# Early key projection for the second head pair in a spare PSUM bank, with the forget-gate cumulative sum moved to a VectorE scan

A Trainium2 kernel in raw Bass, reviewed for correctness before it was run.

## The reference

~~~python
import math
import jax, jax.numpy as jnp
from jax import lax
import numpy as np
D_MODEL = 1024
BATCH = 1
SEQ = 512
DEPTH = 2
N_A = DEPTH // 2
N_B = DEPTH - N_A
N_HEADS = 16
HEAD_DIM = D_MODEL // N_HEADS
D_FF = 4 * D_MODEL
CONV_W = 3
Q_BLOCK = 128
N_MOD = 6
EPS = 1e-6
kernel_name = "yoco_shortconv_fox_adaln_trunk"
def rms_norm(x, g):
    xf = x.astype(jnp.float32)
    y = xf * lax.rsqrt(jnp.mean(xf * xf, axis=-1, keepdims=True) + EPS)
    return y.astype(x.dtype) * g
def modulate(h, shift, scale):
    return h * (1 + scale[:, None, :]) + shift[:, None, :]
def short_conv_mixer(h, w_in, conv_w, w_out):
    d = h.shape[-1]
    u = h @ w_in
    b_g, c_g, xv = jnp.split(u, 3, axis=-1)
    z = c_g * xv
    zc = lax.conv_general_dilated(
        z, conv_w[:, None, :],
        window_strides=(1,), padding=[(CONV_W - 1, 0)],
        dimension_numbers=("NWC", "WIO", "NWC"),
        feature_group_count=d)
    return (b_g * zc) @ w_out
def squared_relu_mlp(h, w1, w2):
    a = jax.nn.relu(h @ w1)
    return (a * a) @ w2
def shared_kv(x, kv_norm_g, w_kv, k_norm_g, w_f, b_f):
    b, s, d = x.shape
    h = rms_norm(x, kv_norm_g)
    k, v = jnp.split(h @ w_kv, 2, axis=-1)
    k = rms_norm(k.reshape(b, s, N_HEADS, HEAD_DIM), k_norm_g)
    v = v.reshape(b, s, N_HEADS, HEAD_DIM)
    log_f = jax.nn.log_sigmoid((h @ w_f + b_f).astype(jnp.float32))
    F = jnp.cumsum(log_f, axis=1)
    return k, v, jnp.transpose(F, (0, 2, 1))
def fox_mixer(h, q_w, q_norm_g, o_w, k, v, F):
    b, s, d = h.shape
    nblk = s // Q_BLOCK
    q = rms_norm((h @ q_w).reshape(b, s, N_HEADS, HEAD_DIM), q_norm_g)
    q_blocks = q.reshape(b, nblk, Q_BLOCK, N_HEADS, HEAD_DIM).transpose(1, 0, 2, 3, 4)
    F_blocks = F.reshape(b, N_HEADS, nblk, Q_BLOCK).transpose(2, 0, 1, 3)
    offsets = jnp.arange(nblk, dtype=jnp.int32) * Q_BLOCK
    key_pos = jnp.arange(s, dtype=jnp.int32)
    scale = 1.0 / math.sqrt(HEAD_DIM)
    def one_block(args):
        qb, Fq, off = args
        logits = jnp.einsum("bqhd,bkhd->bhqk", qb, k).astype(jnp.float32) * scale
        logits = logits + (Fq[..., :, None] - F[..., None, :])
        q_pos = off + jnp.arange(Q_BLOCK, dtype=jnp.int32)
        causal = key_pos[None, :] <= q_pos[:, None]
        logits = jnp.where(causal[None, None], logits, -1e30)
        p = jax.nn.softmax(logits, axis=-1)
        return jnp.einsum("bhqk,bkhd->bqhd", p.astype(v.dtype), v)
    out = lax.map(one_block, (q_blocks, F_blocks, offsets))
    out = out.transpose(1, 0, 2, 3, 4).reshape(b, s, d)
    return out @ o_w
def setup_inputs(seed: int = 0) -> dict:
    key = jax.random.key(seed)
    ks = jax.random.split(key, 24)
    D, H, hd, FF = D_MODEL, N_HEADS, HEAD_DIM, D_FF
    nrm = lambda k, shape, s: jax.random.normal(k, shape, jnp.float32) * s
    gain = lambda k, shape: 1.0 + 0.05 * jax.random.normal(k, shape, jnp.float32)
    return {
        "x": nrm(ks[0], (BATCH, SEQ, D), 1.0),
        "c": nrm(ks[1], (BATCH, D), 1.0),
        "ada_w": nrm(ks[2], (DEPTH, D, N_MOD * D), 0.5 * D ** -0.5),
        "ada_b": nrm(ks[3], (DEPTH, N_MOD * D), 0.1),
        "norm_mix_g": gain(ks[4], (DEPTH, D)),
        "norm_mlp_g": gain(ks[5], (DEPTH, D)),
        "sc_w_in": nrm(ks[6], (N_A, D, 3 * D), D ** -0.5),
        "sc_conv": nrm(ks[7], (N_A, CONV_W, D), CONV_W ** -0.5),
        "sc_w_out": nrm(ks[8], (N_A, D, D), D ** -0.5),
        "kv_norm_g": gain(ks[9], (D,)),
        "w_kv": nrm(ks[10], (D, 2 * D), D ** -0.5),
        "k_norm_g": gain(ks[11], (hd,)),
        "w_f": nrm(ks[12], (D, H), 0.5 * D ** -0.5),
        "b_f": jax.random.uniform(ks[13], (H,), jnp.float32, 1.0, 6.0),
        "q_w": nrm(ks[14], (N_B, D, D), D ** -0.5),
        "q_norm_g": gain(ks[15], (N_B, hd)),
        "o_w": nrm(ks[16], (N_B, D, D), D ** -0.5),
        "mlp_w1": nrm(ks[17], (DEPTH, D, FF), D ** -0.5),
        "mlp_w2": nrm(ks[18], (DEPTH, FF, D), FF ** -0.5),
    }
def reference(x, c, ada_w, ada_b, norm_mix_g, norm_mlp_g, sc_w_in, sc_conv, sc_w_out,
              kv_norm_g, w_kv, k_norm_g, w_f, b_f, q_w, q_norm_g, o_w, mlp_w1, mlp_w2):
    c_act = jax.nn.silu(c)
    k = v = F = None
    for l in range(DEPTH):
        mod = c_act @ ada_w[l] + ada_b[l]
        sh_m, sc_m, g_m, sh_f, sc_f, g_f = jnp.split(mod, N_MOD, axis=-1)
        h = modulate(rms_norm(x, norm_mix_g[l]), sh_m, sc_m)
        if l < N_A:
            y = short_conv_mixer(h, sc_w_in[l], sc_conv[l], sc_w_out[l])
        else:
            i = l - N_A
            y = fox_mixer(h, q_w[i], q_norm_g[i], o_w[i], k, v, F)
        x = x + g_m[:, None, :] * y
        h = modulate(rms_norm(x, norm_mlp_g[l]), sh_f, sc_f)
        x = x + g_f[:, None, :] * squared_relu_mlp(h, mlp_w1[l], mlp_w2[l])
        if l == N_A - 1:
            k, v, F = shared_kv(x, kv_norm_g, w_kv, k_norm_g, w_f, b_f)
    return x
_drawn_inputs = setup_inputs
def setup_inputs(seed=0):
    import zlib
    import numpy as np
    out = dict(_drawn_inputs(seed))
    spreads = {}
    factors = {'kv_norm_g': 8.0, 'k_norm_g': 8.0, 'w_f': 8.0, 'q_norm_g': 8.0}
    for name, (base, spread) in spreads.items():
        noise = np.random.default_rng([zlib.crc32(name.encode()), seed]).standard_normal(out[name].shape)
        drawn = base * np.exp(spread * noise) if base else spread * noise
        out[name] = __import__('jax').numpy.asarray(drawn.astype(out[name].dtype))
    for name, factor in factors.items():
        out[name] = (out[name] * factor).astype(out[name].dtype)
    return out
~~~

## The kernel before

This version passed the check below.

Parts that the change does not touch are left out, as marked.

~~~python
from contextlib import ExitStack
import concourse.bass as bass
from concourse import mybir
F32 = mybir.dt.float32
F32R = mybir.dt.float32r
BF16 = mybir.dt.bfloat16
ALU = mybir.AluOpType
ACT = mybir.ActivationFunctionType
AX_X = mybir.AxisListType.X
P = 128
D = 1024
T = 512
KT = D // P
TT = T // P
FF = 4 * D
CH = FF // D
HEADS = 16
HD = D // HEADS
CONV = 3
NMOD = 6
EPS = 1e-6
MASKED = -1e30
WIN = 0
WOUT = WIN + 3 * KT
MLP0 = WOUT + KT
KVQ = MLP0 + 2 * CH * KT
OUT = KVQ + 3 * KT
MLP1 = OUT + KT
BLOCKS = MLP1 + 2 * CH * KT
GROUP = 4
KVQ_ORDER = [("k", 0), ("v", 0), ("q", 0)] + [(kind, j) for j in range(1, KT) for kind in "qkv"]
BLOCK_OF = {name: KVQ + n for n, name in enumerate(KVQ_ORDER)}
NORM_ORDER = [name for name in KVQ_ORDER if name[0] != "v"]
NORM_OF = {name: n for n, name in enumerate(NORM_ORDER)}
KVQ_BANK = {"q": 0, "k": 1, "v": 2}
MISC = 3
R_C, R_MIX, R_MLP, R_CONV, R_KV, R_KN, R_QN = 0, 8, 24, 40, 64, 72, 73
ROWS = 74
P_OFF = [P * (qt * (qt + 1) // 2) for qt in range(TT)]
P_COLS = P * TT * (TT + 1) // 2
LOGITS_AT = {0: (4, 0), 1: (4, 2 * P), 2: (5, 0), 3: (6, 0)}
Q_TILES = (3, 2, 1, 0)
PT_AT = {0: 1, 1: 5, 3: 8, 2: 9}
PT_BLOCKS = 11
def yoco_trunk(nc, x_in, c_in, ada_w, ada_b, norm_mix_g, norm_mlp_g, sc_w_in, sc_conv, sc_w_out,
               kv_norm_g, w_kv, k_norm_g, w_f, b_f, q_w, q_norm_g, o_w, mlp_w1, mlp_w2, out):
    top = [-(-nc.sbuf_base // 64) * 64]
# ... lines 48 to 58 left out
    def region(nbytes):
        offset = top[0]
        top[0] += nbytes
        return offset
    def stacked(offset, specs):
        made = []
        for name, shape, dt in specs:
# ... lines 66 to 79 left out
        ("v_hi", [P, TT, P], F32R), ("v_lo", [P, TT, P], F32R),
        ("pt_hi", [P, PT_BLOCKS, P], F32R), ("pt_lo", [P, PT_BLOCKS, P], F32R),
        ("probs", [P, P_COLS], F32),
        ("qa_hi", [P, T], F32R), ("qa_lo", [P, T], F32R),
        ("qb_hi", [P, T], F32R), ("qb_lo", [P, T], F32R)])
    q_pad = [(qa_hi, qa_lo), (qb_hi, qb_lo)]
    o_hi, o_lo = stacked(region_o, [("o_hi", act3, F32R), ("o_lo", act3, F32R)])
    z, ada_acc, ada_raw = stacked(region_kv, [
        ("z", [P, KT, T + CONV - 1], F32), ("ada_acc", [P, NMOD * D], F32),
        ("ada_raw", [P, 2, 2 * D], F32)])
    x_rows, = stacked(region_kv, [("x_rows", [P, TT, D], F32)])
    y_rows, = stacked(region_kv, [("y_rows", [P, KT, TT, P], F32)])
    wf_hi, wf_lo, wf_raw, fg_u, fg_l, fg_a, fg_b, fg_p = stacked(region_o, [
        ("wf_hi", [P, KT, P], F32R), ("wf_lo", [P, KT, P], F32R), ("wf_raw", [P, KT, HEADS], F32),
        ("fg_u", [HEADS, T], F32), ("fg_l", [HEADS, T], F32),
        ("fg_a", [HEADS, T // 2 + T], F32), ("fg_b", [HEADS, T // 2 + T], F32),
        ("fg_p", [HEADS, T], BF16)])
    raw = new("raw", [P, 2, KT, 2 * P], F32)
    w_hi = new("w_hi", [P, 2, KT, P], F32R)
    w_lo = new("w_lo", [P, 2, KT, P], F32R)
    rms = new("rms", [P, T], F32)
    ssum = new("ssum", [P, T], F32)
    ta = new("ta", [P, 2, T], F32)
    tb = new("tb", [P, 2, T], F32)
    tc = new("tc", [P, 2, T], F32)
    ty = new("ty", [P, 2, T], F32)
    tv = new("tv", [P, T], F32)
    ident = new("ident", [P, P], F32)
# ... lines 108 to 127 left out
    assert top[0] <= nc.sbuf_usable_end, top[0]
    def mcol(layer, part, j):
        k = (layer * NMOD + part) * KT
        return mod[:, k + j:k + j + 1] if isinstance(j, int) else mod[:, bass.ds(j + k, 1)]
# ... lines 132 to 137 left out
    with ExitStack() as ctx:
        bank = [ctx.enter_context(nc.psum_tensor(f"bank{i}", [P, T], F32)) for i in range(8)]
        def sem(name):
            return ctx.enter_context(nc.semaphore(name))
# ... lines 142 to 191 left out
        normed = sem("normed")
        v_copied = sem("v_copied")
        k_hi_ok = sem("k_hi_ok")
        k_ok = sem("k_ok")
        v_turned = sem("v_turned")
        v_hi_ok = sem("v_hi_ok")
        v_ok = sem("v_ok")
        wf_hi_ok = sem("wf_hi_ok")
        wf_ok = sem("wf_ok")
        wf_zero = sem("wf_zero")
        fg_pe = sem("fg_pe")
        fg_act = sem("fg_act")
        fg_ok = sem("fg_ok")
        pads_ok = sem("pads_ok")
        qp_hi = sem("qp_hi")
        qp_ok = sem("qp_ok")
        s_ok = sem("s_ok")
        max_ok = sem("max_ok")
        exp_ok = sem("exp_ok")
        p_ok = sem("p_ok")
        t_ok = sem("t_ok")
        pt_hi_ok = sem("pt_hi_ok")
        pt_ok = sem("pt_ok")
        pv_ok = sem("pv_ok")
        o_hi_ok = sem("o_hi_ok")
# ... lines 217 to 223 left out
        HALF = [slice(0, T // 2), slice(T // 2, T)]
        ALL = slice(0, T)
        SQ = [0, KT, 2 * KT - 1, 3 * KT - 2]
        def norm_no(n, half):
            return 2 * n - 1 + half if n else 0
        ADA_ORDER = [0, 2, 1, 3] + list(range(4, 2 * NMOD * KT // 4))
        ADA_HALF, ADA_GATE, ADA_MLP, ADA_GATE2, ADA_L1, ADA_ALL = 2, 4, 6, 10, 12, 24
        M_HALF, M_MIX0, M_MLP0, M_MIX1, M_MLP1 = 1, 2, 3, 4, 5
        C_IDENT, C_EPS, C_ONES, C_IDENT_B, C_MASK, C_HEAD, C_PICK, C_NEG_F = 1, 2, 3, 4, 5, 7, 8, 9
        @block.sync
        def _(sp):
            def rows(first, src):
                sp.dma_start(rows_a[first:first + src.shape[0], :], src).then_inc(rows_in, 16)
            rows(R_C, c_in.rearrange("a (k p) -> (a k) p", p=P))
            rows(R_MIX, norm_mix_g.rearrange("l (k p) -> (l k) p", p=P))
# ... lines 239 to 255 left out
            for half in range(2):
                for k in range(KT):
                    if half:
                        sp.wait_ge(ada_used, k + 1)
                    src = ada_w[0, k * P:(k + 1) * P, 0:2 * D].rearrange("p (a b c) -> p a b c", a=2, b=2)
                    sp.dma_start(ada_first[:, k, :, :], src[:, :, half, :]).then_inc(ada_in[k], 16)
                load_pair(half, c_g, half)
            def pairs(first, n, source):
# ... lines 264 to 299 left out
        def _(pool):
# ... lines 301 to 349 left out
            for i, (layer, k, c0, n) in enumerate(todo):
# ... lines 351 to 353 left out
                if i:
                    pool.wait_ge(ada_pool, i)
                pool.wait_ge(ada_more[i % 2], 16 * (i // 2 + 1))
                acc, part_raw = ada_acc[:, c0:c0 + n], ada_raw[:, i % 2, 0:n]
                link(pool.tensor_tensor(part_raw, part_raw, c_act[:, k:k + 1].to_broadcast([P, n]), ALU.mult))
                pool.tensor_tensor(acc, acc, part_raw, ALU.add).then_inc(ada_pool, 1)
                if i + 2 < len(todo):
                    load(i + 2)
            pool.wait_ge(ada_turned, ADA_ALL)
            pool.dma_start(wf_raw[:], w_f.rearrange("(k p) h -> p k h", p=P)).then_inc(wf_loaded, 16)
            after(pool.memset(wf_hi[:].bitcast(F32), 0.0), wf_zero)
            after(pool.memset(wf_lo[:].bitcast(F32), 0.0), wf_zero)
            link(pool.memset(fg_a[:, 0:T // 2], 0.0))
            link(pool.memset(fg_b[:, 0:T // 2], 0.0))
            for half in range(2):
                other = slice((1 - half) * HD, (2 - half) * HD)
                for t in q_pad[half]:
                    after(pool.memset(t[other, :].bitcast(F32), 0.0), pads_ok)
            after(pool.memset(pt_hi[:, 0, :].bitcast(F32), 0.0), pads_ok)
            after(pool.memset(pt_lo[:, 0, :].bitcast(F32), 0.0), pads_ok)
            half = T // 2
            pool.wait_ge(fg_act, 2)
            link(pool.tensor_scalar(fg_u[:], fg_u[:], 0.0, None, ALU.min))
            link(pool.tensor_tensor(fg_a[:, half:], fg_l[:], fg_u[:], ALU.subtract))
            src, dst, shift = fg_a, fg_b, 1
            while shift < T:
                add = pool.tensor_tensor(dst[:, half:], src[:, half:],
                                         src[:, half - shift:half + T - shift], ALU.add)
                link(add)
                src, dst, shift = dst, src, 2 * shift
            f = src[:, half:]
            link(pool.tensor_copy(neg_f[0:HEADS, :], f))
            link(pool.tensor_tensor(fg_u[:], f, neg_f[0:HEADS, :], ALU.subtract))
            link(pool.tensor_copy(neg_f[32:32 + HEADS, :], fg_u[:]))
            link(pool.tensor_copy(fg_p[:], fg_u[:]))
            pool.tensor_tensor(neg_f[64:64 + HEADS, :], fg_u[:], fg_p[:], ALU.subtract).then_inc(fg_ok, 1)
        @block.tensor
        def _(pe):
            mm, turn = nc.tensor.matmul, nc.tensor.transpose
            def products(out, weights_hi, weights_lo, hi, lo, k, cols=ALL):
                mm(out[:, cols], weights_hi, hi[:, k, cols], start=(k == 0), stop=False)
                mm(out[:, cols], weights_hi, lo[:, k, cols], start=False, stop=False)
                return mm(out[:, cols], weights_lo, hi[:, k, cols], start=False, stop=(k == KT - 1))
            def part_of(b, s, out, hi, lo, tiles, ready=None, cols=ALL):
                pe.wait_ge(lo_ok, b + 1)
                for k in tiles:
# ... lines 400 to 402 left out
                return last
            def dense(g, jj, hi, lo, ready=None, between=None):
                if not isinstance(g, int) or g > 0:
                    pe.wait_ge(bank_free, 4 * g + jj - 3)
# ... lines 407 to 411 left out
                else:
                    last = part_of(b, s, out, hi, lo, range(KT), ready)
                last.then_inc(pe_done, 1)
            def layer(first, n, hi, lo, ready):
                with pe.Fori(0, n) as i:
                    for jj in range(GROUP):
                        dense(i + first, jj, hi, lo, ready if jj == 0 else None)
            def norm_sum(n, half):
# ... lines 420 to 422 left out
                pe.wait_ge(sq_half, norm_no(n, half))
                mm(out, ones[:], tb[:, 1, cols], start=False, stop=True).then_inc(norm_pe, 1)
            def last_block(b, hi, lo, n):
                pe.wait_ge(bank_free, b - 3)
                part_of(b, b % 2, bank[3], hi, lo, range(KT), cols=HALF[0]).then_inc(half_done, 1)
                part_of(b, b % 2, bank[7], hi, lo, range(0, 5), cols=HALF[1])
                norm_sum(n, 0)
                part_of(b, b % 2, bank[7], hi, lo, range(5, KT), cols=HALF[1]).then_inc(pe_done, 1)
                norm_sum(n, 1)
            def first_pair(base, targets):
                def step(which, half, k):
# ... lines 434 to 438 left out
                    if half and k == KT - 1:
                        last.then_inc(done, 1)
                for half, lag in ((0, KT), (1, 3)):
                    for k in range(KT + lag):
                        if k < KT:
                            step(0, half, k)
                        if k >= lag:
                            step(1, half, k - lag)
            def block_target(b, out):
                return out, lambda k: w_hi[:, b % 2, k, :], lambda k: w_lo[:, b % 2, k, :], pe_done, (lo_ok, b + 1)
            def ada_turn(first, last):
# ... lines 450 to 479 left out
            pe.wait_ge(x_ok, KT)
            first_h = lambda k: pe.wait_ge(h_ok, H_MIX0 + k + 1)
            for jj in range(2):
                part_of(jj, jj, bank[jj], h_hi, h_lo, range(0, KT // 2), first_h if jj == 0 else None)
            pe.wait_ge(ada_used, 2 * KT)
            ada_turn(ADA_HALF, ADA_GATE)
            for jj in range(2):
                part_of(jj, jj, bank[jj], h_hi, h_lo, range(KT // 2, KT), first_h if jj == 0 else None).then_inc(pe_done, 1)
            for jj in range(2, GROUP):
                dense(0, jj, h_hi, h_lo)
# ... lines 490 to 492 left out
            for jj in range(GROUP):
                dense(WOUT // GROUP, jj, g_hi, g_lo, (lambda k: pe.wait_ge(g_ok, G_CONV + k + 1)) if jj == 0 else None)
            pe.wait_ge(ada_pool, 3 * KT)
            ada_turn(ADA_MLP, ADA_GATE2)
# ... lines 497 to 500 left out
            def mlp(first, h_base, g_base, final):
                def up(c):
                    layer(first // GROUP + 4 * c, 2, h_hi, h_lo, None)
                def down_ready(c):
                    return lambda k: pe.wait_ge(g_ok, g_base + KT * c + k + 1)
                g = first // GROUP
                pe.wait_ge(bank_free, first - 2)
# ... lines 508 to 532 left out
                    v.then_inc(y_turned, 1)
                return go
            pe.wait_ge(ada_pool, 4 * KT)
            pe.wait_ge(bank_free, MLP0)
            ada_turn(ADA_GATE2, ADA_L1)
            mlp(MLP0, H_MLP0, G_MLP0, False)
            pe.wait_ge(ada_red, ADA_ALL)
            last_block(KVQ - 1, g_hi, g_lo, 2)
            EARLY, LATE = range(0, KT // 2), range(KT // 2, KT)
            def kvq(kind, j, tiles, ready=None):
                b = BLOCK_OF[kind, j]
                hi, lo = (g_hi, g_lo) if kind == "q" else (h_hi, h_lo)
                last = part_of(b, b % 2, bank[KVQ_BANK[kind]], hi, lo, tiles, ready)
                if tiles[-1] == KT - 1:
                    last.then_inc(pe_done, 1)
            def head_sum(kind, j):
                pe.wait_ge(hn_sq, NORM_OF[kind, j] + 1)
                mm(bank[MISC][:], ones_head[:], tb[:, 0 if kind == "q" else 1, :], start=True,
                   stop=True).then_inc(hn_pe, 1)
            def v_turn(j):
                pe.wait_ge(v_copied, j + 1)
                for t in range(TT):
                    v = turn(bank[MISC][:, t * P:(t + 1) * P], tb[:, 0, t * P:(t + 1) * P], ident[:])
                v.then_inc(v_turned, 1)
            def logits(h):
# ... lines 558 to 583 left out
            def output(h):
# ... lines 585 to 588 left out
                def prob_t(t, kt):
                    return (t[:, PT_AT[kt]:PT_AT[kt] + TT - kt, :] if kt < 3
                            else t[:, 0:PT_AT[3] + 1:PT_AT[3], :])
                def add(v, kt, t, first=False, end=False):
                    return mm(bank[7][:, min(kt, 2) * P:T], v[:, kt, :], prob_t(t, kt),
                              start=first, stop=end, skip_group_check=True)
                add(v_hi, 0, pt_hi, first=True)
                for kt in range(1, TT):
                    add(v_hi, kt, pt_hi)
                    add(v_hi, kt, pt_lo)
                    add(v_lo, kt, pt_hi)
                add(v_hi, 0, pt_lo)
                last = add(v_lo, 0, pt_hi, end=True)
                last.then_inc(pv_ok, 1)
            pe.wait_ge(consts, C_NEG_F)
            pe.wait_ge(bank_free, KVQ - 2)
            first_pair(H_KV, [(bank[6], lambda k: wf_hi[:, k, :], lambda k: wf_lo[:, k, :], fg_pe, (wf_ok, 1)),
                              block_target(KVQ, bank[KVQ_BANK["k"]])])
            pe.wait_ge(bank_free, KVQ)
            kvq("v", 0, EARLY)
            head_sum("k", 0)
            kvq("v", 0, LATE)
            kvq("q", 0, EARLY, lambda k: pe.wait_ge(h_ok, H_Q + k + 1))
            pe.wait_ge(hn_v, 1)
            v_turn(0)
            kvq("q", 0, LATE, lambda k: pe.wait_ge(h_ok, H_Q + k + 1))
            pe.wait_ge(v_ok, 1)
            head_sum("q", 0)
            pe.wait_ge(fg_ok, 1)
            pe.wait_ge(pads_ok, 6)
            for i in range(KT):
                nxt = i + 1
                logits(2 * i)
                if i:
                    output(2 * i - 1)
                    pe.wait_ge(hn_v, NORM_OF["k", i] + 1)
                    v_turn(i)
                if nxt < KT:
                    pe.wait_ge(normed, 2 * nxt)
                    pe.wait_ge(v_copied, nxt)
                    kvq("q", nxt, range(0, 6))
                turn_probs(2 * i)
                if nxt < KT:
                    kvq("q", nxt, range(6, KT))
                    kvq("k", nxt, range(0, 2))
                    pe.wait_ge(v_ok, nxt)
                    pe.wait_ge(hn_v, NORM_OF["q", nxt])
                    head_sum("q", nxt)
                    kvq("k", nxt, range(2, KT))
                logits(2 * i + 1)
                if nxt < KT:
                    pe.wait_ge(hn_v, NORM_OF["k", nxt])
                    head_sum("k", nxt)
                output(2 * i)
                if nxt < KT:
                    kvq("v", nxt, range(0, 3))
                turn_probs(2 * i + 1)
                if nxt < KT:
                    kvq("v", nxt, range(3, KT))
            output(HEADS - 1)
            pe.wait_ge(bank_free, OUT)
            pe.wait_ge(v_ok, KT)
            for j in range(KT - 1):
                dense(OUT // GROUP + j // GROUP, j % GROUP, o_hi, o_lo,
                      (lambda k: pe.wait_ge(o_ok, 2 * k + 2)) if j == 0 else None)
            last_block(OUT + KT - 1, o_hi, o_lo, 3)
            mlp(MLP1, H_MLP1, G_MLP1, True)
            y_turn(KT - 1)()
        @block.scalar
        def _(act):
# ... lines 659 to 664 left out
            def split(g, jj):
                g, jj = g + jj // GROUP, jj % GROUP
                s, pair = jj % 2, jj // 2
                if isinstance(g, int) and 4 * g + jj in BLOCK_OF.values() and s:
                    act.wait_ge(half_in[pair], 16 * (g - KVQ // 4) + 16)
                else:
                    act.wait_ge(raw_in[pair], 16 * g + 16)
                if not isinstance(g, int) or 4 * g + jj >= 2:
                    act.wait_ge(pe_done, 4 * g + jj - 1)
                go(w_hi[:, s, :, :], raw[:, pair, :, s * P:(s + 1) * P], ACT.Copy).then_inc(hi_ok, 1)
            def groups(first, n, step, written_out=False):
                if written_out:
# ... lines 677 to 682 left out
            def square_tile(m, j, s):
                if not isinstance(m, int) or m >= 2:
                    act.wait_ge(ss_ok, m - 1)
                go(tb[:, s, :], tile3(x, j), ACT.Square).then_inc(sq_ok, 1)
            def norm_root(n, half, cols):
                if n:
# ... lines 689 to 694 left out
                go(tc[:, 0, cols], sums, ACT.Identity, bias=eps_col[:], scale=1.0 / D).then_inc(norm_v, 1)
            def h_tile(m, j, hi, shift, cols=ALL):
                act.wait_ge(hs_ok, m + 1)
                if shift is None:
                    go(hi[:, j, cols], hs_slot(j, cols), ACT.Copy).then_inc(hh_ok, 1)
                else:
                    go(hi[:, j, cols], hs_slot(j, cols), ACT.Identity, bias=shift).then_inc(hh_ok, 1)
            def last_square(n, half, b):
                if half == 0:
# ... lines 704 to 764 left out
            def into_stream(first, n):
                for j in range(KT - 1):
                    step_proj(SQ[n])(first // GROUP + j // GROUP, j % GROUP, j)
                if n == 2:
                    act.wait_ge(wf_loaded, 16)
                    act.wait_ge(wf_zero, 2)
                    go(wf_hi[:, :, 0:HEADS], wf_raw[:], ACT.Copy).then_inc(wf_hi_ok, 1)
            into_stream(WOUT, 1)
            act.wait_ge(mod_ok, M_MLP0)
            norm_in_halves(1, WOUT + KT - 1, H_MLP0, lambda j: mcol(0, 3, j))
            def mlp(first, g_base, final):
                def step_up(c):
                    def step(g, jj, j):
# ... lines 778 to 782 left out
                        act.wait_ge(bank_free, 4 * g + jj + 1)
                        go(tile3(g_hi, j), ta[:, jj % 2, :], ACT.Square).then_inc(g_hi_ok, 1)
                    return step
                def step_down(g, jj, j):
# ... lines 787 to 792 left out
                def y_tile(j):
                    act.wait_ge(y_turned, j + 1)
                    go(y_rows[:, j, :, :], bank[4 + j % 2][:].rearrange("p (t f) -> p t f", f=P),
                       ACT.Copy).then_inc(y_ok, 1)
                g0 = first // GROUP
                with act.Fori(0, CH - 1) as c:
# ... lines 799 to 810 left out
            def forget_gate():
                act.wait_ge(fg_pe, 1)
                go(fg_u[:], bank[6][0:HEADS, :], ACT.Identity, bias=bf_col[:]).then_inc(fg_act, 1)
                link(go(fg_l[:], bank[6][0:HEADS, :], ACT.Abs, bias=bf_col[:]))
                link(go(fg_l[:], fg_l[:], ACT.Exp, scale=-1.0))
                go(fg_l[:], fg_l[:], ACT.Ln, bias=ones[0:HEADS, 0:1]).then_inc(fg_act, 1)
            def after_block(kind, j):
                b = BLOCK_OF[kind, j] + 2
                split(b // GROUP, b % GROUP)
            def head_square(kind, j):
                act.wait_ge(pe_done, BLOCK_OF[kind, j] + 1)
                if kind == "q":
                    act.wait_ge(v_turned, max(j, 1))
                elif j:
                    act.wait_ge(hn_pe, NORM_OF["k", j - 1] + 1)
                go(tb[:, 0 if kind == "q" else 1, :], bank[KVQ_BANK[kind]][:], ACT.Square).then_inc(hn_sq, 1)
            def head_root(kind, j):
                act.wait_ge(hn_pe, NORM_OF[kind, j] + 1)
                if kind == "q":
                    if j:
                        act.wait_ge(qp_ok, 2 * j)
                elif j:
                    act.wait_ge(k_ok, j)
                v, y = (tc[:, 0, :], ty[:, 0, :]) if kind == "q" else (tv[:], ty[:, 1, :])
                link(go(y, bank[MISC][:], ACT.Ln, bias=eps_col[:], scale=1.0 / HD))
                go(y, y, ACT.Exp, scale=-0.5).then_inc(hn_y, 1)
                go(v, bank[MISC][:], ACT.Identity, bias=eps_col[:], scale=1.0 / HD).then_inc(hn_v, 1)
            def k_high(j):
                act.wait_ge(normed, NORM_OF["k", j] + 1)
                if j:
                    act.wait_ge(s_ok, 2 * TT * j)
                go(k_hi[:], ty[:, 1, :], ACT.Copy).then_inc(k_hi_ok, 1)
            def v_copy(j):
                act.wait_ge(pe_done, BLOCK_OF["v", j] + 1)
                if j:
                    act.wait_ge(hn_pe, NORM_OF["q", j] + 1)
                go(tb[:, 0, :], bank[KVQ_BANK["v"]][:], ACT.Copy).then_inc(v_copied, 1)
            def v_high(j):
                act.wait_ge(v_turned, j + 1)
                if j:
                    act.wait_ge(pv_ok, 2 * j)
                go(v_hi[:], bank[MISC][:].rearrange("p (t f) -> p t f", f=P), ACT.Copy).then_inc(v_hi_ok, 1)
            def q_high(h):
                half = h % 2
                own = slice(half * HD, (half + 1) * HD)
                act.wait_ge(normed, NORM_OF["q", h // 2] + 1)
                if h >= 2:
                    act.wait_ge(s_ok, TT * (h - 1))
                go(q_pad[half][0][own, :], ty[own, 0, :], ACT.Copy).then_inc(qp_hi, 1)
            def exponentials(h):
                for i, qt in enumerate(Q_TILES):
# ... lines 862 to 870 left out
            def probs_high(h):
                for i in range(3):
# ... lines 873 to 876 left out
                    go(pt_hi[:, first:first + n, :],
                       bank[4 + i][:, 0:n * P].rearrange("p (b c) -> p b c", c=P),
                       ACT.Copy).then_inc(pt_hi_ok, 1)
            def out_high(h):
                own = slice((h % 2) * HD, (h % 2 + 1) * HD)
                act.wait_ge(pv_ok, h + 1)
                go(o_hi[own, h // 2, :], bank[7][own, :], ACT.Copy).then_inc(o_hi_ok, 1)
            act.wait_ge(norm_pe, norm_no(2, 1))
            act.wait_ge(mod_ok, M_MIX1)
            def query_input(first, last):
                for j in range(first, last):
                    h_tile(H_Q + j, j, g_hi, mcol(1, 0, j))
            head_square("k", 0)
            after_block("k", 0)
            forget_gate()
            query_input(0, KT // 2)
            head_root("k", 0)
            k_high(0)
            v_copy(0)
            after_block("v", 0)
            query_input(KT // 2, KT)
            v_high(0)
            head_square("q", 0)
            after_block("q", 0)
            head_root("q", 0)
            q_high(0)
            q_high(1)
            for i in range(KT):
                nxt = i + 1
                exponentials(2 * i)
                if i:
                    out_high(2 * i - 1)
                    v_high(i)
                    after_block("v", i)
                probs_high(2 * i)
                if nxt < KT:
                    head_square("q", nxt)
                    after_block("q", nxt)
                    head_root("q", nxt)
                    head_square("k", nxt)
                exponentials(2 * i + 1)
                if nxt < KT:
                    head_root("k", nxt)
                out_high(2 * i)
                if nxt < KT:
                    q_high(2 * nxt)
                probs_high(2 * i + 1)
                if nxt < KT:
                    k_high(nxt)
                    after_block("k", nxt)
                    q_high(2 * nxt + 1)
                    v_copy(nxt)
            out_high(HEADS - 1)
            into_stream(OUT, 3)
            norm_in_halves(3, OUT + KT - 1, H_MLP1, lambda j: mcol(1, 3, j))
            mlp(MLP1, G_MLP1, True)
        @block.vector
        def _(dve):
            steps = [0]
            tt, stt, ts = nc.vector.tensor_tensor, nc.vector.scalar_tensor_tensor, nc.vector.tensor_scalar
            def link(ins):
                steps[0] += 1
                ins.then_inc(vec_step, 1)
                dve.wait_ge(vec_step, steps[0])
            def split(g, jj):
# ... lines 942 to 944 left out
                tt(w_lo[:, s, :, :], raw[:, pair, :, s * P:(s + 1) * P], w_hi[:, s, :, :],
                   ALU.subtract).then_inc(lo_ok, 1)
            def groups(first, n, step, written_out=False, j0=0):
                if written_out:
# ... lines 949 to 954 left out
            def add_square(m, s):
                dve.wait_ge(sq_ok, m + 1)
                dve.wait_ge(ss_ok, m)
                tt(ssum[:], ssum[:], tb[:, s, :], ALU.add).then_inc(ss_ok, 1)
            def refine_start(dst, y):
                link(stt(out=dst, in0=y, scalar=-0.5, in1=y, op0=ALU.mult, op1=ALU.mult))
            def refine_end(dst, v, y):
                link(tt(dst, dst, v, ALU.mult))
                link(stt(out=dst, in0=dst, scalar=1.5, in1=y, op0=ALU.add, op1=ALU.mult))
# ... lines 964 to 968 left out
            def scaled(m, j, gain, cols=ALL):
                if m >= 4:
                    dve.wait_ge(h_ok, m - 3)
                stt(out=hs_slot(j, cols), in0=x[:, j, cols], scalar=gain(j), in1=rms[:, cols], op0=ALU.mult,
                    op1=ALU.mult).then_inc(hs_ok, 1)
            def h_low(m, j, shift, hi, lo, cols=ALL):
                dve.wait_ge(hh_ok, m + 1)
                if shift is None:
                    tt(lo[:, j, cols], hs_slot(j, cols), hi[:, j, cols], ALU.subtract).then_inc(h_ok, 1)
                else:
                    stt(out=lo[:, j, cols], in0=hs_slot(j, cols), scalar=shift(j), in1=hi[:, j, cols],
                        op0=ALU.add, op1=ALU.subtract).then_inc(h_ok, 1)
            def make_h(base, n, shift, hi, lo, first=0, last=KT):
                gain = lambda j: gains[:, n, j:j + 1]
                scaled(base + first, first, gain)
# ... lines 984 to 1110 left out
            def into_stream(first, n, layer, part, before_second_group=None):
# ... lines 1112 to 1115 left out
                if n == 2:
                    dve.wait_ge(wf_hi_ok, 1)
                    tt(wf_lo[:, :, 0:HEADS], wf_raw[:], wf_hi[:, :, 0:HEADS], ALU.subtract).then_inc(wf_ok, 1)
            def mlp_gain():
                ada_reduce(ADA_MLP, ADA_GATE2)
# ... lines 1121 to 1124 left out
            def mlp(layer, first, g_base, final):
                def step_up(c):
                    def step(g, jj, j):
                        s = jj % 2
                        split(g, jj + 2)
                        dve.wait_ge(bank_free, 4 * g + jj + 1)
                        tt(tb[:, s, :], ta[:, s, :], ta[:, s, :], ALU.mult).then_inc(g_a, 1)
                        dve.wait_ge(g_a, KT * c + j + (g_base - KT + 1))
                        dve.wait_ge(g_hi_ok, KT * c + j + (g_base + 1))
                        tt(tile3(g_lo, j), tb[:, s, :], tile3(g_hi, j), ALU.subtract).then_inc(g_ok, 1)
                    return step
                def step_final(g, jj, j):
# ... lines 1137 to 1140 left out
                    stt(out=x[:, j, :], in0=bank[jj][:], scalar=mcol(layer, 5, j), in1=x[:, j, :],
                        op0=ALU.mult, op1=ALU.add).then_inc(bank_free, 1)
                g0 = first // GROUP
                with dve.Fori(0, CH - 1) as c:
# ... lines 1145 to 1161 left out
            norm_in_halves(2, KVQ - 1, H_KV, 0, 5, lambda j: cols[:, R_KV + j:R_KV + j + 1], None)
            def after_block(kind, j):
                b = BLOCK_OF[kind, j] + 2
                split(b // GROUP, b % GROUP)
            def root_of(kind):
                return (tc[:, 0, :], ty[:, 0, :]) if kind == "q" else (tv[:], ty[:, 1, :])
            def head_norm(kind, j):
                v, y = root_of(kind)
                n = NORM_OF[kind, j]
                dve.wait_ge(hn_y, n + 1)
                if n:
                    dve.wait_ge(normed, n)
                refine_start(ssum[:], y)
                dve.wait_ge(hn_v, n + 1)
                refine_end(ssum[:], v, y)
                stt(out=y, in0=bank[KVQ_BANK[kind]][:], scalar=q_gain[:] if kind == "q" else cols[:, R_KN:R_KN + 1],
                    in1=ssum[:], op0=ALU.mult, op1=ALU.mult).then_inc(normed, 1)
            def k_low(j):
                dve.wait_ge(k_hi_ok, j + 1)
                tt(k_lo[:], ty[:, 1, :], k_hi[:], ALU.subtract).then_inc(k_ok, 1)
            def v_low(j):
                dve.wait_ge(v_hi_ok, j + 1)
                tt(v_lo[:], bank[MISC][:].rearrange("p (t f) -> p t f", f=P), v_hi[:],
                   ALU.subtract).then_inc(v_ok, 1)
            def q_low(h):
                own = slice((h % 2) * HD, (h % 2 + 1) * HD)
                hi, lo = q_pad[h % 2]
                dve.wait_ge(qp_hi, h + 1)
                tt(lo[own, :], ty[own, 0, :], hi[own, :], ALU.subtract).then_inc(qp_ok, 1)
            def softmax(h):
                slots = slice(TT * (h % 2), TT * (h % 2) + TT)
# ... lines 1193 to 1207 left out
            def probs_low(h):
                for i in range(3):
                    dve.wait_ge(pt_hi_ok, 3 * h + i + 1)
                    first, n = ((1, 4), (5, 4), (9, 2))[i]
                    tt(pt_lo[:, first:first + n, :],
                       bank[4 + i][:, 0:n * P].rearrange("p (b c) -> p b c", c=P),
                       pt_hi[:, first:first + n, :], ALU.subtract).then_inc(pt_ok, 1)
            def out_low(h):
                own = slice((h % 2) * HD, (h % 2 + 1) * HD)
                dve.wait_ge(o_hi_ok, h + 1)
                tt(o_lo[own, h // 2, :], bank[7][own, :], o_hi[own, h // 2, :], ALU.subtract).then_inc(o_ok, 1)
            after_block("k", 0)
            make_h(H_Q, 2, lambda j: mcol(1, 0, j), g_hi, g_lo, 0, KT // 2)
            head_norm("k", 0)
            k_low(0)
            after_block("v", 0)
            make_h(H_Q, 2, lambda j: mcol(1, 0, j), g_hi, g_lo, KT // 2, KT)
            v_low(0)
            after_block("q", 0)
            head_norm("q", 0)
            q_low(0)
            q_low(1)
            for i in range(KT):
                nxt = i + 1
                softmax(2 * i)
                if i:
                    out_low(2 * i - 1)
                    v_low(i)
                    after_block("v", i)
                probs_low(2 * i)
                if nxt < KT:
                    after_block("q", nxt)
                    head_norm("q", nxt)
                softmax(2 * i + 1)
                if nxt < KT:
                    head_norm("k", nxt)
                    q_low(2 * nxt)
                probs_low(2 * i + 1)
                if nxt < KT:
                    k_low(nxt)
                out_low(2 * i)
                if nxt < KT:
                    after_block("k", nxt)
                    q_low(2 * nxt + 1)
            out_low(HEADS - 1)
            dve.wait_ge(normed, 2 * KT)
            dve.wait_ge(v_copied, KT)
            nc.vector.memset(ssum[:], 0.0).then_inc(bank_free, OUT - KVQ)
            dve.wait_ge(bank_free, OUT)
            into_stream(OUT, 3, 1, 2)
            norm_in_halves(3, OUT + KT - 1, H_MLP1, 1, 2, lambda j: gains[:, 3, j:j + 1], lambda j: mcol(1, 3, j))
            mlp(1, MLP1, G_MLP1, True)
_INS = ["x", "c", "ada_w", "ada_b", "norm_mix_g", "norm_mlp_g", "sc_w_in", "sc_conv", "sc_w_out",
        "kv_norm_g", "w_kv", "k_norm_g", "w_f", "b_f", "q_w", "q_norm_g", "o_w", "mlp_w1", "mlp_w2"]
def kernel(**inputs):
# ... lines 1263 to 1267 left out
    for name in _INS:
        a = np.ascontiguousarray(inputs[name])
        arrays[f"in_{name}"] = a
        args.append(nc.dram_tensor(f"in_{name}", a.shape, mybir.dt.from_np(a.dtype), kind="ExternalInput").ap())
    out = nc.dram_tensor("out", arrays["in_x"].shape, F32, kind="ExternalOutput").ap()
# ... lines 1273 to 1276 left out
~~~

## The change

The change fills idle time at the start of the attention phase. It projects block `("k", 1)` right after `("v", 0)` into bank 7, which is free until the first `output`, and reorders the block and norm tables and all three engines' preambles to match. It also replaces GpSimd's log-step prefix sum of the forget gate by one VectorE `tensor_tensor_scan`. GpSimd is left with only the three-way split into `neg_f`.

~~~diff
--- before.py
+++ after.py
@@ -27,13 +27,15 @@
 OUT = KVQ + 3 * KT
 MLP1 = OUT + KT
 BLOCKS = MLP1 + 2 * CH * KT
 GROUP = 4
-KVQ_ORDER = [("k", 0), ("v", 0), ("q", 0)] + [(kind, j) for j in range(1, KT) for kind in "qkv"]
+KVQ_ORDER = [("k", 0), ("v", 0), ("k", 1), ("q", 0), ("q", 1), ("v", 1)]
+KVQ_ORDER += [(kind, j) for j in range(2, KT) for kind in "qkv"]
 BLOCK_OF = {name: KVQ + n for n, name in enumerate(KVQ_ORDER)}
-NORM_ORDER = [name for name in KVQ_ORDER if name[0] != "v"]
+NORM_ORDER = [("k", 0), ("q", 0), ("k", 1), ("q", 1)] + [(kind, j) for j in range(2, KT) for kind in "qk"]
 NORM_OF = {name: n for n, name in enumerate(NORM_ORDER)}
-KVQ_BANK = {"q": 0, "k": 1, "v": 2}
+KVQ_BANK = {(kind, j): "qkv".index(kind) for kind, j in KVQ_ORDER}
+KVQ_BANK["k", 1] = 7
 MISC = 3
 R_C, R_MIX, R_MLP, R_CONV, R_KV, R_KN, R_QN = 0, 8, 24, 40, 64, 72, 73
 ROWS = 74
 P_OFF = [P * (qt * (qt + 1) // 2) for qt in range(TT)]
@@ -88,12 +90,12 @@
         ("z", [P, KT, T + CONV - 1], F32), ("ada_acc", [P, NMOD * D], F32),
         ("ada_raw", [P, 2, 2 * D], F32)])
     x_rows, = stacked(region_kv, [("x_rows", [P, TT, D], F32)])
     y_rows, = stacked(region_kv, [("y_rows", [P, KT, TT, P], F32)])
-    wf_hi, wf_lo, wf_raw, fg_u, fg_l, fg_a, fg_b, fg_p = stacked(region_o, [
+    wf_hi, wf_lo, wf_raw, fg_u, fg_l, fg_f, fg_p = stacked(region_o, [
         ("wf_hi", [P, KT, P], F32R), ("wf_lo", [P, KT, P], F32R), ("wf_raw", [P, KT, HEADS], F32),
         ("fg_u", [HEADS, T], F32), ("fg_l", [HEADS, T], F32),
-        ("fg_a", [HEADS, T // 2 + T], F32), ("fg_b", [HEADS, T // 2 + T], F32),
+        ("fg_f", [HEADS, T], F32),
         ("fg_p", [HEADS, T], BF16)])
     raw = new("raw", [P, 2, KT, 2 * P], F32)
     w_hi = new("w_hi", [P, 2, KT, P], F32R)
     w_lo = new("w_lo", [P, 2, KT, P], F32R)
@@ -200,8 +202,9 @@
         wf_ok = sem("wf_ok")
         wf_zero = sem("wf_zero")
         fg_pe = sem("fg_pe")
         fg_act = sem("fg_act")
+        fg_sum = sem("fg_sum")
         fg_ok = sem("fg_ok")
         pads_ok = sem("pads_ok")
         qp_hi = sem("qp_hi")
         qp_ok = sem("qp_ok")
@@ -362,27 +365,16 @@
             pool.wait_ge(ada_turned, ADA_ALL)
             pool.dma_start(wf_raw[:], w_f.rearrange("(k p) h -> p k h", p=P)).then_inc(wf_loaded, 16)
             after(pool.memset(wf_hi[:].bitcast(F32), 0.0), wf_zero)
             after(pool.memset(wf_lo[:].bitcast(F32), 0.0), wf_zero)
-            link(pool.memset(fg_a[:, 0:T // 2], 0.0))
-            link(pool.memset(fg_b[:, 0:T // 2], 0.0))
             for half in range(2):
                 other = slice((1 - half) * HD, (2 - half) * HD)
                 for t in q_pad[half]:
                     after(pool.memset(t[other, :].bitcast(F32), 0.0), pads_ok)
             after(pool.memset(pt_hi[:, 0, :].bitcast(F32), 0.0), pads_ok)
             after(pool.memset(pt_lo[:, 0, :].bitcast(F32), 0.0), pads_ok)
-            half = T // 2
-            pool.wait_ge(fg_act, 2)
-            link(pool.tensor_scalar(fg_u[:], fg_u[:], 0.0, None, ALU.min))
-            link(pool.tensor_tensor(fg_a[:, half:], fg_l[:], fg_u[:], ALU.subtract))
-            src, dst, shift = fg_a, fg_b, 1
-            while shift < T:
-                add = pool.tensor_tensor(dst[:, half:], src[:, half:],
-                                         src[:, half - shift:half + T - shift], ALU.add)
-                link(add)
-                src, dst, shift = dst, src, 2 * shift
-            f = src[:, half:]
+            f = fg_f[:]
+            pool.wait_ge(fg_sum, 1)
             link(pool.tensor_copy(neg_f[0:HEADS, :], f))
             link(pool.tensor_tensor(fg_u[:], f, neg_f[0:HEADS, :], ALU.subtract))
             link(pool.tensor_copy(neg_f[32:32 + HEADS, :], fg_u[:]))
             link(pool.tensor_copy(fg_p[:], fg_u[:]))
@@ -541,9 +533,9 @@
             EARLY, LATE = range(0, KT // 2), range(KT // 2, KT)
             def kvq(kind, j, tiles, ready=None):
                 b = BLOCK_OF[kind, j]
                 hi, lo = (g_hi, g_lo) if kind == "q" else (h_hi, h_lo)
-                last = part_of(b, b % 2, bank[KVQ_BANK[kind]], hi, lo, tiles, ready)
+                last = part_of(b, b % 2, bank[KVQ_BANK[kind, j]], hi, lo, tiles, ready)
                 if tiles[-1] == KT - 1:
                     last.then_inc(pe_done, 1)
             def head_sum(kind, j):
                 pe.wait_ge(hn_sq, NORM_OF[kind, j] + 1)
@@ -602,13 +594,14 @@
                 last.then_inc(pv_ok, 1)
             pe.wait_ge(consts, C_NEG_F)
             pe.wait_ge(bank_free, KVQ - 2)
             first_pair(H_KV, [(bank[6], lambda k: wf_hi[:, k, :], lambda k: wf_lo[:, k, :], fg_pe, (wf_ok, 1)),
-                              block_target(KVQ, bank[KVQ_BANK["k"]])])
+                              block_target(KVQ, bank[KVQ_BANK["k", 0]])])
             pe.wait_ge(bank_free, KVQ)
             kvq("v", 0, EARLY)
             head_sum("k", 0)
             kvq("v", 0, LATE)
+            kvq("k", 1, range(KT))
             kvq("q", 0, EARLY, lambda k: pe.wait_ge(h_ok, H_Q + k + 1))
             pe.wait_ge(hn_v, 1)
             v_turn(0)
             kvq("q", 0, LATE, lambda k: pe.wait_ge(h_ok, H_Q + k + 1))
@@ -620,26 +613,33 @@
                 nxt = i + 1
                 logits(2 * i)
                 if i:
                     output(2 * i - 1)
-                    pe.wait_ge(hn_v, NORM_OF["k", i] + 1)
+                    pe.wait_ge(hn_v, 2 * i + 2)
                     v_turn(i)
+                else:
+                    pe.wait_ge(hn_v, NORM_OF["k", 1])
+                    head_sum("k", 1)
                 if nxt < KT:
                     pe.wait_ge(normed, 2 * nxt)
                     pe.wait_ge(v_copied, nxt)
                     kvq("q", nxt, range(0, 6))
                 turn_probs(2 * i)
                 if nxt < KT:
                     kvq("q", nxt, range(6, KT))
-                    kvq("k", nxt, range(0, 2))
+                    if i:
+                        kvq("k", nxt, range(0, 2))
                     pe.wait_ge(v_ok, nxt)
                     pe.wait_ge(hn_v, NORM_OF["q", nxt])
                     head_sum("q", nxt)
-                    kvq("k", nxt, range(2, KT))
+                    if i:
+                        kvq("k", nxt, range(2, KT))
                 logits(2 * i + 1)
-                if nxt < KT:
+                if i and nxt < KT:
                     pe.wait_ge(hn_v, NORM_OF["k", nxt])
                     head_sum("k", nxt)
+                if i == 0:
+                    pe.wait_ge(normed, NORM_OF["k", 1] + 1)
                 output(2 * i)
                 if nxt < KT:
                     kvq("v", nxt, range(0, 3))
                 turn_probs(2 * i + 1)
@@ -822,9 +822,9 @@
                 if kind == "q":
                     act.wait_ge(v_turned, max(j, 1))
                 elif j:
                     act.wait_ge(hn_pe, NORM_OF["k", j - 1] + 1)
-                go(tb[:, 0 if kind == "q" else 1, :], bank[KVQ_BANK[kind]][:], ACT.Square).then_inc(hn_sq, 1)
+                go(tb[:, 0 if kind == "q" else 1, :], bank[KVQ_BANK[kind, j]][:], ACT.Square).then_inc(hn_sq, 1)
             def head_root(kind, j):
                 act.wait_ge(hn_pe, NORM_OF[kind, j] + 1)
                 if kind == "q":
                     if j:
@@ -843,9 +843,9 @@
             def v_copy(j):
                 act.wait_ge(pe_done, BLOCK_OF["v", j] + 1)
                 if j:
                     act.wait_ge(hn_pe, NORM_OF["q", j] + 1)
-                go(tb[:, 0, :], bank[KVQ_BANK["v"]][:], ACT.Copy).then_inc(v_copied, 1)
+                go(tb[:, 0, :], bank[KVQ_BANK["v", j]][:], ACT.Copy).then_inc(v_copied, 1)
             def v_high(j):
                 act.wait_ge(v_turned, j + 1)
                 if j:
                     act.wait_ge(pv_ok, 2 * j)
@@ -890,12 +890,14 @@
             after_block("k", 0)
             forget_gate()
             query_input(0, KT // 2)
             head_root("k", 0)
-            k_high(0)
             v_copy(0)
             after_block("v", 0)
             query_input(KT // 2, KT)
+            head_square("k", 1)
+            after_block("k", 1)
+            k_high(0)
             v_high(0)
             head_square("q", 0)
             after_block("q", 0)
             head_root("q", 0)
@@ -907,24 +909,28 @@
                 if i:
                     out_high(2 * i - 1)
                     v_high(i)
                     after_block("v", i)
+                else:
+                    head_root("k", 1)
                 probs_high(2 * i)
                 if nxt < KT:
                     head_square("q", nxt)
                     after_block("q", nxt)
                     head_root("q", nxt)
-                    head_square("k", nxt)
+                    if i:
+                        head_square("k", nxt)
                 exponentials(2 * i + 1)
-                if nxt < KT:
+                if i and nxt < KT:
                     head_root("k", nxt)
                 out_high(2 * i)
                 if nxt < KT:
                     q_high(2 * nxt)
                 probs_high(2 * i + 1)
                 if nxt < KT:
                     k_high(nxt)
-                    after_block("k", nxt)
+                    if i:
+                        after_block("k", nxt)
                     q_high(2 * nxt + 1)
                     v_copy(nxt)
             out_high(HEADS - 1)
             into_stream(OUT, 3)
@@ -1173,9 +1179,9 @@
                     dve.wait_ge(normed, n)
                 refine_start(ssum[:], y)
                 dve.wait_ge(hn_v, n + 1)
                 refine_end(ssum[:], v, y)
-                stt(out=y, in0=bank[KVQ_BANK[kind]][:], scalar=q_gain[:] if kind == "q" else cols[:, R_KN:R_KN + 1],
+                stt(out=y, in0=bank[KVQ_BANK[kind, j]][:], scalar=q_gain[:] if kind == "q" else cols[:, R_KN:R_KN + 1],
                     in1=ssum[:], op0=ALU.mult, op1=ALU.mult).then_inc(normed, 1)
             def k_low(j):
                 dve.wait_ge(k_hi_ok, j + 1)
                 tt(k_lo[:], ty[:, 1, :], k_hi[:], ALU.subtract).then_inc(k_ok, 1)
@@ -1217,12 +1223,16 @@
                 dve.wait_ge(o_hi_ok, h + 1)
                 tt(o_lo[own, h // 2, :], bank[7][own, :], o_hi[own, h // 2, :], ALU.subtract).then_inc(o_ok, 1)
             after_block("k", 0)
             make_h(H_Q, 2, lambda j: mcol(1, 0, j), g_hi, g_lo, 0, KT // 2)
+            dve.wait_ge(fg_act, 2)
+            link(ts(fg_u[:], fg_u[:], 0.0, None, ALU.min))
+            nc.vector.tensor_tensor_scan(fg_f[:], fg_l[:], fg_u[:], 0.0, ALU.add, ALU.subtract).then_inc(fg_sum, 1)
+            after_block("v", 0)
+            make_h(H_Q, 2, lambda j: mcol(1, 0, j), g_hi, g_lo, KT // 2, KT)
+            after_block("k", 1)
             head_norm("k", 0)
             k_low(0)
-            after_block("v", 0)
-            make_h(H_Q, 2, lambda j: mcol(1, 0, j), g_hi, g_lo, KT // 2, KT)
             v_low(0)
             after_block("q", 0)
             head_norm("q", 0)
             q_low(0)
@@ -1233,22 +1243,26 @@
                 if i:
                     out_low(2 * i - 1)
                     v_low(i)
                     after_block("v", i)
+                else:
+                    head_norm("k", 1)
                 probs_low(2 * i)
                 if nxt < KT:
                     after_block("q", nxt)
                     head_norm("q", nxt)
                 softmax(2 * i + 1)
+                if i and nxt < KT:
+                    head_norm("k", nxt)
                 if nxt < KT:
-                    head_norm("k", nxt)
                     q_low(2 * nxt)
                 probs_low(2 * i + 1)
                 if nxt < KT:
                     k_low(nxt)
                 out_low(2 * i)
+                if i and nxt < KT:
+                    after_block("k", nxt)
                 if nxt < KT:
-                    after_block("k", nxt)
                     q_low(2 * nxt + 1)
             out_low(HEADS - 1)
             dve.wait_ge(normed, 2 * KT)
             dve.wait_ge(v_copied, KT)
~~~

## The check

The check is the build for the chip, then a run in the instruction-level simulator with its race detector on. The run must end, and the outputs must be finite and agree with the reference within bounds. The ways it can end:

A. it passes
B. a data race: two accesses to the same memory (SBUF, PSUM or DRAM) that nothing orders, a PSUM bank conflict among them
C. a semaphore race: a wait that different increments can meet, or an increment or clear that is not ordered with a wait and can change what the wait sees
D. deadlock or hang: instructions wait on each other for ever, whether the build finds the cycle, the simulator stops, or the run times out
E. NaN or inf turns up in an output or on the way
F. wrong values: finite, but they differ from the reference by more than the check allows
G. a read of memory that was never written or still holds another tile's data, or an access out of bounds
H. the build refuses the kernel: no space, an operand or instruction that the hardware rules do not allow, or a check of the builder such as low-precision accumulation
I. the chip stops the program with an error

## The review, before the run

**Block order.** `KVQ_ORDER` gives k0=96, v0=97, k1=98, q0=99, q1=100, v1=101, q2=102, k2=103.
- PE issues the blocks in that order, so `pe_done` reaches 97, 98, 99, 100, 101, 102 for the blocks that the waits name.
- The ACT and DVE `after_block` calls split 98, 99, 100, 101, then 102 in trip 0 and 103 onward from trip 1. Neither engine skips or repeats a block. The loads are not shown and presumably follow `KVQ_ORDER`.

**Bank 7.** PE writes k1 there after `bank_free >= KVQ` and after the `h` tiles are ready, so the earlier readers are finished. The later readers are `head_square("k", 1)` on ACT and `head_norm("k", 1)` on DVE. The next writer, `output(0)`, waits for `normed >= 3`. DVE norms in the order k0, q0, k1, so that wait is exact. Safe.

**Bank MISC.** PE sums in the order k0, q0, k1, q1, and ACT takes roots in the same order.
- `hn_v >= 2` before the k1 sum means that q0's root has read the bank.
- `hn_v >= 3` before the q1 sum means the same for k1.
- `hn_v >= 2 * i + 2` before `v_turn(i)` gives 4 at i=1, which is q1. Safe.

**Forget gate.** DVE waits for `fg_act >= 2`, and a `link` separates the clamp from the scan. The scan computes `(l + state) - min(u, 0)`, the same running sum as before. `fg_sum` orders the GpSimd reads, and its overwrite of `fg_u`, after the scan. The zero padding is no longer needed. ACT runs `forget_gate` before `query_input`, so DVE's new wait closes no cycle.

**Trip 0 progress.** ACT's `head_root("k", 1)` needs the k1 sum, which PE issues before `turn_probs(0)`. DVE's `head_norm("k", 1)` follows `softmax(0)`. `output(0)` then finds `normed >= 3`. No cycle was found.

**`hn_sq`: the place that deserves the least trust.** ACT increments it once per `head_square`, in program order. The new ACT preamble runs `head_square("k", 0)`, then `head_square("k", 1)`, then `head_square("q", 0)`. Those raise `hn_sq` to 1, 2 and 3.

The consumer is `pe.wait_ge(hn_sq, NORM_OF[kind, j] + 1)`. The new `NORM_ORDER` is k0, q0, k1, q1, so `NORM_OF["q", 0]` is 1 and `head_sum("q", 0)` waits for only 2. The k1 square supplies that second count. The q0 square is the third.

`head_sum("q", 0)` then reads `tb[:, 0, :]`, which `head_square("q", 0)` writes. Looking for another edge from that write to the read:
- `pe.wait_ge(v_ok, 1)` comes from `v_low(0)`, which follows ACT's `v_high(0)`. That precedes the q0 square on ACT, so it does not cover it.
- `hn_v >= 1`, `v_copied >= 1`, `lo_ok >= 100` and the `h_ok` waits all come from still earlier work.
- In the other direction, the square waits for `pe_done >= 100` and `v_turned >= 1`. PE reaches both before `head_sum("q", 0)`.

So ACT's write and PE's read of `tb[:, 0, :]` are unordered. When q0 finishes, ACT may start the square while PE, having `v_ok`, starts the sum. `v_low(0)` and the square can both become ready after `v_high(0)` and take similar time, so nothing guarantees the right order. If PE wins, it sums the copied v0 data and q0 is wrongly normalised.

In the old order k0, q0, q1, k1, the squares and the norm table agreed. The new norm table fits the sum, root and `normed` sequences but not the square sequence. For k1 the wait of 3 is merely later than needed. From q1 on the counts agree again.

**Numerics.** A sequential fp32 scan of 512 terms in place of the tree sum should be harmless. The scan's operands share partitions 0 to 15 and are all F32.

Chances: A 6%, B 84%, C 2%, D 2%, E 0.5%, F 3.5%, G 0.5%, H 1%, I 0.5%.

Forecast: B

## The result

The version failed with a data race.

~~~text
RaceCondition: Single-core race (core 0)
READ(tb_86) without proper synchronization with prior op WRITE(tb_86) which is Activation instruction #302, but this READ is only synchronized with Activation instructions through #301.
Prior Instruction I-6677 : ACT Activation wait:S[v_turned]>=1 out=[dt.float32@tb_86_set:[[1024, 128], [1, 512]]] in=[dt.float32@bank0_set:[[512, 128], [1, 512]], 0, 1, 0] func=ActivationFunctionType.Square  update:S[hn_sq]++1
Current Instruction I-3020 :  PE Matmult wait:S[hn_sq]>=2 out=[dt.float32@bank3_set:[[512, 128], [1, 512]]] in=[dt.float32@tb_86_set:[[1024, 128], [1, 512]], dt.float32@ones_head_92_set:[[128, 128], [1, 128]]] start_tensor_calc=True stop_tensor_calc=True tile_size=(128, 128) tile_position=(0, 0)  update:S[hn_pe]++1
~~~

## The repair

A later version passed the same check. Against the failing version:

~~~diff
--- before.py
+++ after.py
@@ -27,18 +27,19 @@
 OUT = KVQ + 3 * KT
 MLP1 = OUT + KT
 BLOCKS = MLP1 + 2 * CH * KT
 GROUP = 4
 KVQ_ORDER = [("k", 0), ("v", 0), ("k", 1), ("q", 0), ("q", 1), ("v", 1)]
 KVQ_ORDER += [(kind, j) for j in range(2, KT) for kind in "qkv"]
 BLOCK_OF = {name: KVQ + n for n, name in enumerate(KVQ_ORDER)}
 NORM_ORDER = [("k", 0), ("q", 0), ("k", 1), ("q", 1)] + [(kind, j) for j in range(2, KT) for kind in "qk"]
 NORM_OF = {name: n for n, name in enumerate(NORM_ORDER)}
+SQUARE_OF = {name: n for n, name in enumerate(name for name in KVQ_ORDER if name[0] != "v")}
 KVQ_BANK = {(kind, j): "qkv".index(kind) for kind, j in KVQ_ORDER}
 KVQ_BANK["k", 1] = 7
 MISC = 3
 R_C, R_MIX, R_MLP, R_CONV, R_KV, R_KN, R_QN = 0, 8, 24, 40, 64, 72, 73
 ROWS = 74
 P_OFF = [P * (qt * (qt + 1) // 2) for qt in range(TT)]
 P_COLS = P * TT * (TT + 1) // 2
 LOGITS_AT = {0: (4, 0), 1: (4, 2 * P), 2: (5, 0), 3: (6, 0)}
 Q_TILES = (3, 2, 1, 0)
@@ -532,19 +533,19 @@
             last_block(KVQ - 1, g_hi, g_lo, 2)
             EARLY, LATE = range(0, KT // 2), range(KT // 2, KT)
             def kvq(kind, j, tiles, ready=None):
                 b = BLOCK_OF[kind, j]
                 hi, lo = (g_hi, g_lo) if kind == "q" else (h_hi, h_lo)
                 last = part_of(b, b % 2, bank[KVQ_BANK[kind, j]], hi, lo, tiles, ready)
                 if tiles[-1] == KT - 1:
                     last.then_inc(pe_done, 1)
             def head_sum(kind, j):
-                pe.wait_ge(hn_sq, NORM_OF[kind, j] + 1)
+                pe.wait_ge(hn_sq, SQUARE_OF[kind, j] + 1)
                 mm(bank[MISC][:], ones_head[:], tb[:, 0 if kind == "q" else 1, :], start=True,
                    stop=True).then_inc(hn_pe, 1)
             def v_turn(j):
                 pe.wait_ge(v_copied, j + 1)
                 for t in range(TT):
                     v = turn(bank[MISC][:, t * P:(t + 1) * P], tb[:, 0, t * P:(t + 1) * P], ident[:])
                 v.then_inc(v_turned, 1)
             def logits(h):
                 hi, lo = q_pad[h % 2]
~~~

## Which parts matter

Each of these was run through the same check:

- only the part of the repair at lines 36 to 36 (from `KVQ_BANK = {(kind, j): "qkv".index(kind) for kind, j in KVQ_ORDER}`) of the failing version: failed with a data race, as before

## Why

**The fault.** `hn_sq` counts head squares in the order in which ACT issues them. The wait takes its threshold from a table in a different order.

- ACT's new preamble calls `head_square("k", 0)`, then `head_square("k", 1)`, then `head_square("q", 0)`. Each does `.then_inc(hn_sq, 1)`, so they raise the count to 1, 2 and 3.
- The new table begins `NORM_ORDER = [("k", 0), ("q", 0), ("k", 1), ("q", 1)]`, so `NORM_OF["q", 0]` is 1.
- PE waits with `pe.wait_ge(hn_sq, NORM_OF[kind, j] + 1)`, which gives 2 for q0.

The second increment comes from the square of k1, which writes `tb[:, 1, :]`. `head_sum("q", 0)` reads `tb[:, 0, :]`, which, of these three squares, only the third writes. The wait is one short.

Before the change, `NORM_ORDER` was `KVQ_ORDER` without the v blocks: k0, q0, q1, k1 and so on. ACT squared in that order too, so one table served both uses. The change put k1's square ahead of q0's, but left k1's sum, root and norm after q0's. One index could no longer serve both sequences.

**How the message arises.** The reader is a PE matmul with `wait:S[hn_sq]>=2` into `bank3`, which is `MISC`. Under the new table only `head_sum("q", 0)` has that threshold. The writer is an ACT `Square` from `bank0`, the q bank, with `wait:S[v_turned]>=1`. That wait alone would fit q0 or q1, since it is `max(j, 1)`.

The instruction numbers point to q0. PE's `pe.wait_ge(v_ok, 1)` comes from `v_low(0)`, which waits for `v_high(0)`. In ACT's code `v_high(0)` stands directly before `head_square("q", 0)`. A read that is "only synchronized with Activation instructions through #301", with the write at #302, matches those two calls. No other wait that PE passes before the sum depends on the q0 square.

**The repair.** `SQUARE_OF` lists `KVQ_ORDER` without v: k0, k1, q0, q1, then q2, k2 and so on. That is the order of ACT's `head_square` calls. `head_sum` now waits for `SQUARE_OF[kind, j] + 1`, which is 3 for q0. That count is met only by q0's own increment.

This cures the race, because the wait now covers the write that the matmul reads. It adds no cycle: the q0 square needs `pe_done >= 100` and `v_turned >= 1`, and PE supplies both before this sum.

For k1 the threshold drops from 3 to 2, its own square. That was never the fault; the old wait of 3 was only later than necessary. All other pairs keep their numbers.

The run of parts agrees. The definition of `SQUARE_OF` alone still failed with a data race. The changed wait does the work, and the definition only supplies its table. The changed wait alone would name an undefined table (not run).

`NORM_OF` stays right for `hn_pe`, `hn_v`, `hn_y` and `normed`, whose order is k0, q0, k1, q1. The repair leaves bank 7, the scan and the split order alone, and the repaired version passed with them.

**Not settled.** No run shows what values the failing version would have produced. The message calls the ACT write prior and the PE read current, which suggests that the detector recorded the write first, but it gives no times.

## On a chip

The hazard is real, and whether it does harm depends on timing: the Trainium skill's architecture overview says that the engines run in parallel and synchronize only through semaphores, and no semaphore here holds PE back until ACT's square is written. If PE reads first, it sums all or part of the copied v0 data still in `tb[:, 0, :]`, and the q0 block that feeds heads 0 and 1 is wrongly normalised. This rests on that page and the code; no run on a chip is shown.

## The review in hindsight

The review named the fault and the right letter. The deciding step was to number the increments by ACT's program order and set them beside the new table: "Those raise `hn_sq` to 1, 2 and 3", against "`head_sum("q", 0)` waits for only 2".

It then looked for any other edge that might order the write before the read. Its remark that `v_low(0)` follows `v_high(0)`, which "precedes the q0 square on ACT, so it does not cover it", corresponds closely to the tool's #301 and #302. It also rightly called k1's wait of 3 merely late, and saw that the counts agree again from q1 on.

Its clearances of bank 7, `MISC`, the scan and trip 0 are consistent with the repaired version, which passed without changing any of them. No real flaw shows in the evidence.

## What to carry to other kernels

When a change moves one stage of a pipeline ahead of the others, list the order of increments of each semaphore separately and compare it with the table that gives its wait thresholds. Without further edges, one index table fits several semaphores only while the increments of each come in the table's order. A count met by an earlier neighbour's increment lets the wait pass without covering the data it guards. Look then for another edge from that exact write to the read, because an edge from the instruction just before the write is not enough.
